# A change to a kernel

A Trainium2 kernel in Tile. Each change is traced through the code before it is run; then its result is given, and at the end why.

## The inputs

From the reference program:

~~~python
D_MODEL = 1024
BATCH = 1
SEQ = 256
DEPTH = 1
DEC_BATCH = 1
DEC_SEQ = 1024
PAST_LEN = 128
N_GROUPS = 4
D_POOL = D_MODEL
D_CONV = D_MODEL
D_FNET = D_MODEL
G_POOL = D_POOL // N_GROUPS
G_FNET = D_FNET // N_GROUPS
POOL_WINDOWS = (2, 4, 8, 16)
CONV_WIDTH = 31
CONV_PAD = CONV_WIDTH // 2
D_FF = 4 * D_MODEL
D_PLE = 256
N_BRANCH = 3
D_IN = D_POOL + 2 * D_CONV + D_FNET + N_BRANCH * D_MODEL
SPLITS = (D_POOL, D_POOL + 2 * D_CONV, D_POOL + 2 * D_CONV + D_FNET)
EPS = 1e-6
kernel_name = "hybrid_pool_conv_fourier_encoder"
_first_inputs = setup_inputs
_narrow_inputs = setup_inputs
~~~

The reference program's inputs, by name, type and shape:

~~~text
x_prompt: float32 [1, 256, 1024]
x_sample: float32 [1, 1024, 1024]
p_prompt: float32 [1, 1, 256, 256]
p_sample: float32 [1, 1, 1024, 256]
norm_mix_g: float32 [1, 1024]
w_in: float32 [1, 1024, 7168]
b_gate: float32 [1, 3072]
pool_w: float32 [1, 4, 256, 256]
pool_scale: float32 [1, 1024]
conv_w: float32 [1, 31, 1024]
conv_b: float32 [1, 1024]
conv_ln_g: float32 [1, 1024]
conv_ln_b: float32 [1, 1024]
conv_out_w: float32 [1, 1024, 1024]
fnet_w: float32 [1, 4, 256, 256]
w_o: float32 [1, 1024, 1024]
norm_ff_g: float32 [1, 1024]
w_ff1: float32 [1, 1024, 4096]
w_ff2: float32 [1, 4096, 1024]
norm_ple_g: float32 [1, 1024]
w_ple_gate: float32 [1, 1024, 1024]
w_ple_proj: float32 [1, 256, 1024]
final_norm_g: float32 [1024]
~~~

## The kernel

This version passes the check below. Parts that the changes do not touch are left out, as marked.

~~~python
from collections import deque
import numpy as np
import concourse.bass as bass
import concourse.tile as tile
from concourse import mybir
F32 = mybir.dt.float32
F32R = mybir.dt.float32r
AF = mybir.ActivationFunctionType
ALU = mybir.AluOpType
P = 128
KT = 8
S = 1024
R = 256
T = S + R
SLOT = 1288
WIDE = 1328
GAP = 15
TAPS = 31
# ... lines 19 to 24 stand in the diff
V_GMIX, V_GFF, V_GPLE, V_GFIN, V_BG, V_PS, V_CB, V_LG, V_LB, V_CWT = 0, 8, 16, 24, 32, 56, 64, 72, 80, 88
NV = V_CWT + KT * TAPS
NEDGE = 4 * 40
NCONST = NV + P + 10 + 1 + 4 + NEDGE
class Weights:
    def __init__(self, nc, pool, units):
        self.nc, self.pool, self.units = nc, pool, units
        self.raw, self.split = {}, {}
        self.loaded = self.prepared = self.at = 0
    def load(self, upto, parts=1):
        todo = []
        while self.loaded < min(upto, len(self.units)):
            i = self.loaded
            if self.units[i][1] is not None:
                self.raw[i] = self.pool.tile([P, 1024], F32, tag="wr", bufs=2, name=f"wr{i}")
                for c in range(0, 1024, 1024 // parts):
                    cols = slice(c, c + 1024 // parts)
                    todo.append(lambda t=self.raw[i][:, cols], src=self.units[i][1][:, cols]:
                                self.nc.sync.dma_start(out=t, in_=src))
# ... lines 44 to 53 left out
    def prepare_parts(self, parts):
        raw = self.raw.pop(self.prepared)
        hi, lo = self.operands()
        for c in range(0, 1024, 1024 // parts):
            cols = slice(c, c + 1024 // parts)
# ... lines 59 to 62 left out
    def operands(self):
        i = self.prepared
        self.prepared += 1
        self.split[i] = tuple(self.pool.tile([P, 1024], F32R, tag=t, bufs=3, name=f"{t}{i}") for t in ("wh", "wl"))
        return self.split[i]
    def prepare(self, upto):
        nc = self.nc
        while self.prepared < min(upto, len(self.units)):
            i = self.prepared
            self.load(i + 1)
            raw = self.raw.pop(i)
            eng = self.units[i][0]
            hi, lo = self.operands()
            if eng in "dq":
                nc.vector.tensor_copy(out=hi, in_=raw)
            else:
                nc.scalar.activation(out=hi, in_=raw, func=AF.Copy)
            (nc.gpsimd if eng in "pq" else nc.vector).tensor_tensor(
                out=lo, in0=raw, in1=hi[:, :].bitcast(F32), op=ALU.subtract)
    def next(self, ahead=2, loads=3):
        i = self.at
        self.at += 1
        self.prepare(i + 1 + ahead)
        self.load(i + loads + ahead)
        return self.split.pop(i)
def trunk_tile(tc, nc, a):
    from contextlib import ExitStack
# ... lines 90 to 101 stand in the diff
    count = [0]
    def slot(tag, dt=F32, name="x"):
        count[0] += 1
        cols = WIDE if tag in "vc" else SLOT
        return bp.tile([P, cols], dt, tag=tag, bufs=BUFS[tag], name=f"{name}{count[0]}")
# ... lines 107 to 118 stand in the diff
    o = NV
    ident = cst[:, o:o + P]
    o += P
    mhalf = cst[:, o:o + 10]
    o += 10
    ones_col = cst[:, o:o + 1]
    o += 1
# ... lines 126 to 130 left out
    def vec(base, i):
        return cst[:, base + i:base + i + 1]
    bg = deque()
    def pump(budget):
        while bg and budget > 0:
            try:
                budget -= next(bg[0])
            except StopIteration:
# ... lines 139 to 150 stand in the diff
    TB = tuple((b, b, n) for b, n in NB)
    def mtile(ps, w, xs, wcs, blocks=TB, xo=0, first=True, last=True):
        for j, (x, wc) in enumerate(zip(xs, wcs)):
            passes(ps, w, x, wc, xo, blocks, first and j == 0, last and j == len(xs) - 1)
    def split(src, tag, name, cols=T, lo_tag=None, eng=dve):
        hi = slot(tag, dt=F32R, name=name + "h")
        lo = slot(lo_tag or tag, dt=F32R, name=name + "l")
# ... lines 158 to 163 stand in the diff
        for _ in token_sums(pc, ss, lo, hi):
            pass
        return rsqrt_of(pc, n)
    def token_sums(pc, ss, lo=0, hi=T):
        for j in range((hi - lo) // P):
            pe.matmul(pc[:, j:j + 1], ss[:, lo + j * P:lo + (j + 1) * P], ones_col, start=True, stop=True)
            yield
    def rsqrt_of(pc, n):
        count[0] += 1
        c = cp.tile([P, 10], F32, tag="cmp", bufs=2, name=f"cmp{count[0]}")
        r = cp.tile([P, 10], F32, tag="cmr", bufs=2, name=f"cmr{count[0]}")
        dve.tensor_scalar(out=c[:, :n], in0=pc[:, :n], scalar1=1.0 / 1024.0, scalar2=EPS,
                          op0=ALU.mult, op1=ALU.add)
        pool.tensor_tensor(out=r[:, :n], in0=c[:, :n], in1=mhalf[:, :n], op=ALU.pow)
        return r
    def token_rows(r, dst, lo=0, hi=T, by_dma=True):
        n = (hi - lo) // P
        if by_dma:
            ps = sm_psum()
            pe.matmul(ps[:n, :P], r[:, :n], ident, start=True, stop=True)
            count[0] += 1
            rt = cp.tile([10, P], F32, tag="cmt", bufs=1, name=f"cmt{count[0]}")
            act.activation(out=rt[:n, :], in_=ps[:n, :P], func=AF.Copy)
            d = dp.tile([1, T], F32, tag=f"rt{count[0]}", name=f"d_rt{count[0]}")
            sp.dma_start(out=d[:, lo:hi].rearrange("o (j p) -> (o j) p", p=P), in_=rt[:n, :])
            sp.dma_start(out=dst[:, lo:hi], in_=d[:, lo:hi].to_broadcast([P, hi - lo]))
            return
        for j0 in range(0, n, 4):
            ps = sm_psum()
            m = min(4, n - j0)
            for j in range(m):
                pe.matmul(ps[:, j * P:(j + 1) * P], r[:, j0 + j:j0 + j + 1].to_broadcast([P, P]), ident,
                          start=True, stop=True)
            act.activation(out=dst[:, lo + j0 * P:lo + (j0 + m) * P], in_=ps[:, :m * P], func=AF.Copy)
    def token_stat(ss, dst, by_dma=True):
        token_rows(token_rsqrt(ss), dst, by_dma=by_dma)
    def stat_steps(ss, dst, k0, k1):
        r = []
        return {k0: lambda: r.append(token_rsqrt(ss)), k1: lambda: token_rows(r[0], dst)}
    w_in = a["w_in"]
    folded = [spill(1024, "wf") for _ in range(8)]
    pool_in = [spill(2048, "wp") for _ in range(3)]
    w_fold = a["w_fold"]
    units = [("d", a["w_proj"][0]), ("d", a["w_proj"][1]), ("d", a["w_fnet"][0]), ("d", w_fold[0]), ("d", w_fold[1])]
    units += [("d", a["w_fnet"][1])] + [("p", w_fold[i]) for i in range(2, 6)] + [("q", w_fold[6]), ("q", w_fold[7])] + [(None, None)] * 2
    units += [("p", pool_in[g][:, n * 1024:(n + 1) * 1024]) for g in (2, 1, 0) for n in (1, 0)]
    units += [("a", w_in[24]), ("a", w_in[25])]
    units += [("a", folded[g]) for g in range(4)]
    units += [("a", a["w_sp"])]
    units += [("a", folded[4 + g]) for g in range(4)]
    for i in range(8):
        units += [("a", w_in[8 + i]), ("a", w_in[i])]
        if i < 7:
# ... lines 217 to 231 stand in the diff
        sp.dma_start(out=t[:, :1024], in_=a["w_pool"][b])
        return t
    PARTS = (slice(0, 512), slice(512, T)), (slice(0, T),)
    pt = []
    halves = W.load(1, 2)
    halves[0]()
    for k in range(2):
        t = slot("q", name="pT")
        for cols in PARTS[k]:
            sp.dma_start(out=t[:, cols], in_=a["pT"][k][:, cols])
        pt.append(t)
        if k == 0:
            halves[1]()
    W.load(2)
    F = []
    for k in range(KT):
        t = slot("F", name="xT")
        sp.dma_start(out=t[:, :T], in_=a["xT"][k])
        F.append(t)
    sp.dma_start(out=cst, in_=a["cst"])
    wpr = pool_raw(0, "s")
    W.load(4)
    rb = row_tile("rb")
    proj_d = spill(8 * T, "proj")
    ph, mw_t, mw_d, X = [], [], [], []
    ss = slot("c", name="ss")
    def square(k):
        if k == 0:
            act.activation(out=ss[:, :T], in_=F[k][:, :T], func=AF.Square)
        else:
            sq = slot("v", name="sq")
# ... lines 263 to 267 left out
    def proj(ps, w, i, k, between=None):
# ... lines 269 to 275 left out
        sp.dma_start(out=proj_d[:, i * T:(i + 1) * T], in_=prj.pop(i)[:, :T])
# ... lines 277 to 291 left out
        for src, h, l, n in ((pm_[:, :512], t[:, :512], t[:, 512:1024], 512),
                             (ps_[:4], mid[0][:4, g * 256:(g + 1) * 256], mid[1][:4, g * 256:(g + 1) * 256], 256)):
# ... lines 294 to 305 left out
    def fold_step(g, h, eng=act):
        w, m = W.next(0, 1), wp[g // 2]
        ps = mm_psum()
# ... lines 309 to 314 left out
        src = ps[:, :1024].rearrange("p (k n j) -> p n k j", n=2, k=4)
        cols = slice(h * 512, (h + 1) * 512)
# ... lines 317 to 332 left out
        sp.dma_start(out=pool_in[g].rearrange("p (n x) -> p n x", n=2)[:, :, cols],
                     in_=st[:, :1024].rearrange("p (n x) -> p n x", n=2))
# ... lines 335 to 338 left out
        hi = slot("R", dt=F32R, name="xnh")
        xnh.append(hi)
        return act.activation(out=hi[:, :T], in_=F[k][:, :T], func=AF.Copy)
    def xn_lo(k, eng=dve):
        lo = slot("R", dt=F32R, name="xnl")
# ... lines 344 to 346 left out
    E = mybir.EngineType
    with tc.manual_schedule(engines={E.PE, E.DVE, E.Activation, E.Pool}):
        steps = W.prepare_parts(2)
# ... lines 350 to 356 left out
        for _ in steps:
# ... lines 358 to 360 left out
        wp = [pool_slots(), None]
        W.prepare(2)
        w = W.next(0, 1)
        pss = [mm_psum(), mm_psum()]
        for k, blocks, inner in ((0, TB[:1], 1), (0, TB[1:], 1), (1, TB, 0)):
            (wh, wl), (xh, xl) = w, ph[k]
            order = [(j, n) for j in range(3) for n in range(2)]
            if not inner:
                order.sort(key=lambda jn: jn[1])
            for j, n in order:
                ww, xx = ((wh, xh), (wl, xh), (wh, xl))[j]
                wc = k * 512 + n * P
# ... lines 373 to 393 left out
        ps = proj_tile(4)
# ... lines 395 to 401 left out
        wp[1] = pool_slots()
# ... lines 403 to 406 left out
        ps = mm_psum()
# ... lines 408 to 410 left out
        ps = mm_psum()
# ... lines 412 to 472 left out
        last = xn_hi(7), xn_lo(7)
# ... lines 474 to 507 left out
    def pooled(i, u):
        win = 1 + i // 2
        e = edge[:, (win - 1) * 40:win * 40]
        s, lo, hi = u, 0, 1304
        bufs = [slot("c", name="w1"), slot("c", name="w2")]
# ... lines 513 to 523 left out
        for c0, c1, e0 in ((8, 16, 0), (1024, 1048, 8), (1288, 1296, 32)):
            dve.tensor_tensor(out=s[:, c0:c1], in0=s[:, c0:c1], in1=e[:, e0:e0 + c1 - c0], op=ALU.mult)
        r = bufs[win % 2]
        for c0, n, o0 in ((8, S, 0), (1040, R, S)):
# ... lines 528 to 532 left out
    def pair(xs, blocks=TB, between=()):
        between = dict(between)
        ws = [W.next(), W.next(1)]
        pss = [mm_psum(), mm_psum()]
        for k in range(len(xs) + 2):
            for n in range(2):
                j = k - 2 * n
                if 0 <= j < len(xs):
                    ins = passes(pss[n], ws[n], xs[j], K8[j], 0, blocks, j == 0, j == len(xs) - 1)
            if k in between:
                with tc.issue_after(ins.ins):
                    between[k]()
        return pss
    inside = {}
    def single():
        w = W.next()
        ps = mm_psum()
        for j in range(KT):
            ins = passes(ps, w, X[j], K8[j], 0, TB, j == 0, j == KT - 1)
            if j in inside:
                with tc.issue_after(ins.ins):
                    inside.pop(j)()
        return ps
    def up_evac(i, ps):
        u = slot("v", name="up")
        for c0, c1 in ((0, 8), (1032, 1040), (1296, 1304)):
# ... lines 559 to 564 left out
        ps = single()
# ... lines 566 to 570 left out
    Z = []
# ... lines 572 to 586 left out
    for i, ps in enumerate(pss_u):
# ... lines 588 to 592 left out
        ps = single()
# ... lines 594 to 611 left out
        for po, xo, n in blocks:
# ... lines 613 to 625 left out
        ps = mm_psum()
        mtile(ps, w, Z, K8, EB)
        u_evac(("e", g), ps, EB, EW)
    wh, wl = W.next()
    dve.tensor_copy(out=wh.rearrange("p (k j) -> p k j", k=KT)[:, :, 4:8],
                    in_=f32(wl.rearrange("p (k j) -> p k j", k=KT)[:, :, 0:4]))
    ps = mm_psum()
# ... lines 633 to 640 left out
        ps = mm_psum()
        mtile(ps, w, Z, K8, OB, xo=EW)
# ... lines 643 to 688 left out
    SW, waiting, free = [], deque(), []
    def swish_splits():
        while free and waiting:
            SW.append(split(C[waiting.popleft()], "R", "sw"))
            yield 1.4
    def layernorm():
# ... lines 695 to 703 left out
        ss = slot("v", name="lss")
        for i in range(8):
# ... lines 706 to 710 left out
            else:
                sq = slot("c", name="lsq")
# ... lines 713 to 715 left out
        rb = row_tile("rb")
# ... lines 717 to 719 left out
        for i in range(8):
# ... lines 721 to 728 left out
            waiting.append(i)
            yield from swish_splits()
    for i in range(8):
        pg = single()
# ... lines 733 to 737 left out
        for c0, c1 in ((0, 8), (520, 527), (655, HV), (HV, HV + 7), (HV + 519, HV + 527), (HV + 655, 2 * HV)):
# ... lines 739 to 755 left out
    def reload(d, tag="s", name="rl", cols=T, dt=F32):
        t = slot(tag, dt=dt, name=name)
        (pool if dt == F32R else sp).dma_start(out=t[:, :cols], in_=d)
        return t
    X = SW
    M = [None] * 8
# ... lines 762 to 795 left out
        for j, pair in enumerate(PAIRS):
# ... lines 797 to 814 left out
    def last_tokens(g, loc, ps):
# ... lines 816 to 826 left out
        last = loc["last"] = cp.tile([P, 8], F32, tag="last", bufs=2, name=f"last{count[0]}")
# ... lines 828 to 837 left out
        eng.tensor_tensor(out=y[:, :T], in0=y[:, :T], in1=gt[:, :T], op=ALU.mult)
# ... lines 839 to 842 left out
    def position_dft(m, loc):
        g, ct = divmod(m, 2)
        gt = reload(gate_d[16 + m])
        ps = mm_psum()
# ... lines 847 to 872 left out
        add = [loc[g]["last"][:, 4 * ct + n:4 * ct + n + 1] for n in range(4)]
# ... lines 874 to 886 left out
    steps = [("conv", 0), ("conv", 1)] + [("pool", 0), ("pool", 1)]
# ... lines 888 to 893 left out
    loc = [{} for _ in range(4)]
    ahead = deque(step_load(*s) for s in steps[:2])
    for n, (kind, m) in enumerate(steps):
        if n + 2 < len(steps):
            ahead.append(step_load(*steps[n + 2]))
        now = ahead.popleft()
        if kind == "pool":
            pool_out(m, *now)
            continue
# ... lines 903 to 907 left out
        if m == 7:
            first = channel_dft(0, loc[0])
            inside.update({0: lambda: (usp_load(), dft_load(0, "R")),
                           1: lambda: dft_load(1, "R"),
                           2: lambda: (dft_load(2, "R"), dft_load(3, "R"))})
            inside.update({k: lambda: next(first) for k in range(4, KT)})
        if m == 0:
            pss = pair(X)
# ... lines 916 to 922 stand in the diff
            pass
        dve.tensor_tensor(out=now[:, :T], in0=ps[:, :T], in1=now[:, :T], op=ALU.mult)
        gated.append((7, now))
        for g in range(3):
            if g < 2:
                m_load(g + 2)
            pos = [position_dft(2 * g + ct, loc) for ct in range(2)]
            chan = channel_dft(g + 1, loc[g + 1])
            for c in "0000C00C1C011C+1C111":
                if c == "+":
                    gate_mult(pool)
                    gate_add()
                else:
                    next(chan if c == "C" else pos[int(c)])
# ... lines 937 to 943 stand in the diff
                gate_add()
# ... lines 945 to 1064 stand in the diff
                             in_=proj_d.rearrange("p (k t) -> p k t", t=T)[:, 4 * h:4 * h + 4, S:T])
    with tc.manual_schedule(engines={E.PE, E.DVE, E.Activation, E.Pool}):
# ... lines 1067 to 1073 stand in the diff
            return t[:, (n % 4) * R:(n % 4 + 1) * R]
        def gate_a(n):
            t = quarter(tk, n)
            dve.tensor_tensor(out=t, in0=pss[n][:, :R], in1=rb2[:, S:T], op=ALU.mult)
            act.activation(out=t, in_=t, func=AF.Sigmoid)
        def gate_b(n):
            i = order[n]
            t = quarter(tk, n)
            h = H[i][:, S:T]
            dve.tensor_tensor(out=t, in0=t, in1=quarter(pj2[i // 4], i), op=ALU.mult)
            dve.tensor_tensor(out=h, in0=h, in1=t, op=ALU.add)
        def gate_c(n, eng, between=lambda: None):
            i = order[n]
            h = H[i][:, S:T]
            sq = wk[:, (1 + n % 4) * R:(2 + n % 4) * R] if n else fs2
            act.activation(out=sq, in_=h, func=AF.Square)
            between()
            if n:
                eng.tensor_tensor(out=fs2, in0=fs2, in1=sq, op=ALU.add)
            act.activation(out=quarter(hy[i // 4], i), in_=h, func=AF.Copy, scale=vec(V_GFIN, i))
        def out_first(i, eng):
            y = H[i][:, :S]
            if eng is dve:
                dve.scalar_tensor_tensor(out=y, in0=y, scalar=vec(V_GFIN, i), in1=rb[:, :S],
                                         op0=ALU.mult, op1=ALU.mult)
            else:
                eng.tensor_tensor(out=y, in0=y, in1=rb[:, :S], op=ALU.mult)
            sp.dma_start(out=a["yT"][i][:, :S], in_=y)
        by_dve = {4: (0, 1), 5: (2,), 6: (3,)}
        by_pool = {4: (4,), 7: (5,)}
        base = W.at
        for n, i in enumerate(order):
            w = kept[i] if i in kept else W.next(0, 1)
            if n == 3:
                r = token_rsqrt(fs, 0, S)
                W.prepare(base + 3)
            if n == 4:
# ... lines 1111 to 1117 stand in the diff
                gate_c(m, pool)
            for k in by_dve.get(n, ()):
                out_first(k, dve)
            if n < 2:
                next(steps)
            if n == 7:
                gate_b(6)
# ... lines 1125 to 1128 left out
            if n == 1:
                next(steps, None)
            if n == 0:
                W.load_into([slot("s", name="wr") for _ in range(2)])
            for k in by_pool.get(n, ()):
                out_first(k, pool)
            if n != 2:
                W.prepare(base + n + 1)
            if 0 < n < 3:
                k = 3 + n
                act.activation(out=H[k][:, :S], in_=H[k][:, :S], func=AF.Copy, scale=vec(V_GFIN, k))
# ... lines 1140 to 1144 left out
        token_rows(r, rb, S, T, by_dma=False)
# ... lines 1146 to 1182 left out
    hi = _round12(t)
# ... lines 1184 to 1189 left out
def _edge_table():
# ... lines 1191 to 1202 left out
    return out.reshape(1, 160)
def _layout(i):
    f = np.float32
    def unit(w, m):
        return w.reshape(KT, P, m, P).transpose(2, 1, 0, 3).reshape(m, P, KT * P)
    out = {}
    out["xT"] = np.ascontiguousarray(np.concatenate([i["x_sample"][0], i["x_prompt"][0]], 0).T).reshape(KT, P, T)
    out["pT"] = np.ascontiguousarray(np.concatenate([i["p_sample"][0, 0], i["p_prompt"][0, 0]], 0).T).reshape(2, P, T)
    w = i["w_in"][0]
    wf = w[:, 3 * 1024:4 * 1024]
    cols = []
    mid = np.zeros((1024, P), f)
    for g in range(4):
        b = wf[:, g * 256:(g + 1) * 256]
        fold = np.zeros((1024, P), f)
        fold[:, 1:] = b[:, :128:-1]
        mid[:, g] = b[:, 128]
        cols += [b[:, :128], fold]
    out["w_in"] = unit(np.concatenate([w[:, 1024:3 * 1024]] + cols + [w[:, 4 * 1024:]], 1), 48)
    out["w_fold"] = w[:, :1024].reshape(2, 512, 4, 2, P).transpose(2, 0, 4, 3, 1).reshape(8, P, 1024)
    out["w_sp"] = unit(mid, 1)[0]
    out["w_conv"] = unit(i["conv_out_w"][0], 8)
# ... lines 1225 to 1231 stand in the diff
    def cols_of(v, n):
        return v.reshape(n, P).T
    cst = [cols_of(i[n], m) for n, m in (
        ("norm_mix_g", 8), ("norm_ff_g", 8), ("norm_ple_g", 8), ("final_norm_g", 8), ("b_gate", 24),
        ("pool_scale", 8), ("conv_b", 8), ("conv_ln_g", 8), ("conv_ln_b", 8))]
    cst.append(i["conv_w"][0].reshape(TAPS, KT, P).transpose(2, 1, 0).reshape(P, KT * TAPS))
    cst += [np.eye(P, dtype=f), np.full((P, 10), -0.5, f), np.ones((P, 1), f),
# ... lines 1239 to 1242 left out
    return {k: np.ascontiguousarray(v, dtype=f) for k, v in out.items()}
def kernel(**inputs):
    import concourse.bacc as bacc
    from concourse.bass_utils import run_bass_kernel_spmd
    arrays = _layout({k: np.asarray(v) for k, v in inputs.items()})
    nc = bacc.Bacc("TRN2", target_bir_lowering=False, num_devices=1)
    aps = {k: nc.dram_tensor(f"in_{k}", v.shape, F32, kind="ExternalInput").ap() for k, v in arrays.items()}
    aps["yT"] = nc.dram_tensor("out_yT", (KT, P, T), F32, kind="ExternalOutput").ap()
    with tile.TileContext(nc) as tc:
        trunk_tile(tc, nc, aps)
    res = run_bass_kernel_spmd(nc, [{f"in_{k}": v for k, v in arrays.items()}], core_ids=[0])
    y = res.results[0]["out_yT"].reshape(1024, T)
    return (np.ascontiguousarray(y[:, S:].T).reshape(1, R, 1024), np.ascontiguousarray(y[:, :S].T).reshape(1, S, 1024))
~~~

## The check

Each version is built for the chip and then run in the instruction-level simulator with its race detector on. The run must end, and the outputs must be finite and agree with the reference within bounds. A version can fail by a data race, a semaphore race, a deadlock, NaN or inf, wrong values, a read of memory that it has not written, or a refusal by the build. The simulator fills memory that was never written with NaN and refuses most reads of bytes that still belong to an earlier tile. Tile gives a tile its slot at its first write; tiles of one tag take their slots in the order in which the code first writes them, while other ready work may be reordered; a deadlock over slots is found when the kernel is built.

## Change 1, to the kernel above

~~~diff
--- before.py
+++ after.py
@@ -19,6 +19,8 @@
 HT = (TAPS + 1) // 2
 HV = 664
 HC = 648
+NH = T // 2
+HB = ((0, 0, 320), (512, 320, 320))
 NB = ((0, 512), (512, 512), (1024, 256))
 EW, OW = 642, 638
 EPS = 1e-6
@@ -90,12 +92,20 @@
     with ExitStack() as ctx:
         _trunk(ctx, tc, nc, a)
 def _trunk(ctx, tc, nc, a):
+    from contextlib import ExitStack
     cp = ctx.enter_context(tc.tile_pool(name="const", bufs=1))
     wp = ctx.enter_context(tc.tile_pool(name="wts", bufs=2))
     bp = ctx.enter_context(tc.tile_pool(name="big", bufs=1))
     dp = ctx.enter_context(tc.tile_pool(name="spill", bufs=1, space=bass.MemoryType.DRAM))
-    pm = ctx.enter_context(tc.tile_pool(name="pm", bufs=2, space=bass.MemoryType.PSUM))
-    pq = ctx.enter_context(tc.tile_pool(name="pq", bufs=2, space=bass.MemoryType.PSUM))
+    psum = {}
+    def psum_pools(stack, n, **pools):
+        psum.clear()
+        for name, (banks, bufs) in pools.items():
+            pool_ = stack.enter_context(tc.tile_pool(name=f"{name}{n}", bufs=bufs, space=bass.MemoryType.PSUM,
+                                                     reuse_waits="tile"))
+            psum[name] = pool_, banks
+    stage_psum = ExitStack()
+    psum_pools(stage_psum, 0, mm=(3, 2), sm=(1, 2))
     ctx.enter_context(tc.manual_schedule(engines={mybir.EngineType.SP}))
     dve, act, pe, pool, sp = nc.vector, nc.scalar, nc.tensor, nc.gpsimd, nc.sync
     BUFS = dict(R=16, F=8, v=2, c=2, q=2, s=3)
@@ -107,12 +117,14 @@
     def spill(cols, name):
         count[0] += 1
         return dp.tile([P, cols], F32, tag=f"{name}{count[0]}", name=f"d_{name}{count[0]}")
+    def psum_tile(tag):
+        count[0] += 1
+        pool_, banks = psum[tag]
+        return pool_.tile([P, 512 * banks], F32, tag=tag, name=f"{tag}{count[0]}")
     def mm_psum():
-        count[0] += 1
-        return pm.tile([P, 1536], F32, tag="mm", name=f"mm{count[0]}")
+        return psum_tile("mm")
     def sm_psum():
-        count[0] += 1
-        return pq.tile([P, 512], F32, tag="sm", name=f"sm{count[0]}")
+        return psum_tile("sm")
     def f32(ap):
         return ap.bitcast(F32)
     cst = cp.tile([P, NCONST], F32, name="cst")
@@ -139,12 +151,12 @@
                 bg.popleft()
     def drain():
         pump(1e9)
-    def passes(ps, w, x, wc, xo, blocks, first, last, between=None):
+    def passes(ps, w, x, wc, xo, blocks, first, last, between=None, resumed=False):
         (wh, wl), (xh, xl) = w, x
         for n, (ww, xx) in enumerate(((wh, xh), (wh, xl), (wl, xh))):
             for po, xb, size in blocks:
                 ins = pe.matmul(ps[:, po:po + size], ww[:, wc:wc + P], xx[:, xo + xb:xo + xb + size],
-                                start=first and n == 0, stop=last and n == 2)
+                                start=first and n == 0, stop=last and n == 2, skip_group_check=resumed)
                 if between:
                     next(between, None)
         return ins
@@ -158,6 +170,16 @@
         act.activation(out=hi[:, :cols], in_=src[:, :cols], func=AF.Copy)
         eng.tensor_tensor(out=lo[:, :cols], in0=src[:, :cols], in1=f32(hi[:, :cols]), op=ALU.subtract)
         return hi, lo
+    def half_operand(src, tag, name, eng=dve):
+        t = slot(tag, dt=F32R, name=name)
+        hi, lo = t[:, :NH], t[:, NH:2 * NH]
+        act.activation(out=hi, in_=src, func=AF.Copy)
+        eng.tensor_tensor(out=lo, in0=src, in1=f32(hi), op=ALU.subtract)
+        return hi, lo
+    def by_blocks(x):
+        return x.rearrange("p (b c) -> p b c", c=NH // 2)
+    def half_of(ps):
+        return ps[:, :1024].rearrange("p (b c) -> p b c", c=512)[:, :, :NH // 2]
     def token_rsqrt(ss, lo=0, hi=T):
         n = (hi - lo) // P
         pc = sm_psum()
@@ -217,15 +239,12 @@
             units += [("a", w_in[26 + 2 * i]), ("a", w_in[27 + 2 * i])]
     units += [("a", w_in[40 + i]) for i in range(8)]
     units += [("d", a["w_conv"][i]) for i in range(8)]
-    units += [("d", a["w_o"][i]) for i in range(8)]
-    for j in range(8):
-        units += [("d", a["w_ff1"][4 * j + i]) for i in range(4)]
-        units += [("d", a["w_ff2"][4 * j + i]) for i in range(4)]
-    units += [("q", a["w_gate"][i]) for i in range(8)] + [("p", a["w_gate"][i]) for i in range(5)]
+    units += [("a", a["w_o"][i]) for _ in range(2) for i in range(8)]
     def row_tile(name):
         count[0] += 1
         return cp.tile([P, T], F32, tag="rb", bufs=1, name=f"{name}_{count[0]}")
-    W = Weights(nc, wp, units)
+    wpool = wp
+    W = Weights(nc, wpool, units)
     K8 = [k * P for k in range(KT)]
     def pool_raw(b, tag):
         t = slot(tag, name="wpr")
@@ -916,7 +935,9 @@
         ps = pss[m] if m < 2 else single()
         if m < 7:
             conv_out(m, ps, now)
-    X = []
+    MG = [[None] * KT, [None] * KT]
+    def merged_split(k, half, eng=dve):
+        MG[half][k] = half_operand(M[k][:, half * NH:half * NH + NH], "R", "mg", eng)
     bs = row_tile("bs")
     with tc.manual_schedule(engines={E.PE, E.DVE, E.Activation, E.Pool}):
         for _ in first:
@@ -937,7 +958,9 @@
             for _ in chan:
                 pass
             if g == 2:
-                X += [split(M[k], "R", "mg", eng=(dve, pool)[k]) for k in range(2)]
+                for k in range(2):
+                    for half in range(2):
+                        merged_split(k, half, (dve, pool)[k])
             next(pos[1])
             gate_mult(pool)
             if g < 2:
@@ -945,120 +968,387 @@
         pos = [position_dft(6 + ct, loc) for ct in range(2)]
         for _ in range(6):
             next(pos[0])
-        X += [split(M[2], "R", "mg")]
+        merged_split(2, 0)
+        merged_split(2, 1)
         gate_add()
         next(pos[0])
         gate_mult(pool)
         for _ in range(6):
             next(pos[1])
-        X += [split(M[3], "R", "mg")]
+        merged_split(3, 0)
+        merged_split(3, 1)
         gate_add()
         next(pos[1])
         gate_mult(pool)
         for k in range(4, KT):
             if k > 5:
                 gate_add()
-            X.append(split(M[k], "R", "mg"))
+            merged_split(k, 0)
+        for k in range(4, KT):
+            merged_split(k, 1)
     H = [None] * 8
-    ss = None
-    def square_sum(i, ss, h, lo=0, hi=T, tag="v", sq_tag="q"):
-        if ss is None:
-            ss = slot(tag, name="hss")
-            act.activation(out=ss[:, lo:hi], in_=h[:, lo:hi], func=AF.Square)
-        else:
-            sq = slot(sq_tag, name="hsq")
-            act.activation(out=sq[:, lo:hi], in_=h[:, lo:hi], func=AF.Square)
-            dve.tensor_tensor(out=ss[:, lo:hi], in0=ss[:, lo:hi], in1=sq[:, lo:hi], op=ALU.add)
-        return ss
-    def scaled_split(h, g, name):
-        hi = slot("R", dt=F32R, name=name + "h")
-        lo = slot("R", dt=F32R, name=name + "l")
-        act.activation(out=hi[:, :T], in_=h[:, :T], func=AF.Copy, scale=g)
-        dve.scalar_tensor_tensor(out=lo[:, :T], in0=h[:, :T], scalar=g, in1=f32(hi[:, :T]),
-                                 op0=ALU.mult, op1=ALU.subtract)
-        return hi, lo
-    def h_evac(i, ps):
-        nonlocal ss
-        x = reload(a["xT"][i])
-        H[i] = slot("F", name="h")
-        dve.tensor_tensor(out=H[i][:, :T], in0=ps[:, :T], in1=x[:, :T], op=ALU.add)
-        ss = square_sum(i, ss, H[i])
-    for i, ps in enumerate(pair(X)):
-        h_evac(i, ps)
-    for i in range(2, 8):
-        h_evac(i, single())
-    X = [scaled_split(H[k], vec(V_GFF, k), "hn") for k in range(KT)]
+    HALF = (slice(0, NH), slice(NH, T))
+    h_d = [spill(T, "h") for _ in range(KT)]
+    def half_square(ss, h, half, first):
+        cols = HALF[half]
+        if first:
+            act.activation(out=ss[:, cols], in_=h[:, cols], func=AF.Square)
+            return
+        sq = slot("q", name="hsq")
+        act.activation(out=sq[:, :NH], in_=h[:, cols], func=AF.Square)
+        dve.tensor_tensor(out=ss[:, cols], in0=ss[:, cols], in1=sq[:, :NH], op=ALU.add)
+    def residual(i, half):
+        x = slot("s", name="x")
+        sp.dma_start(out=x[:, :NH], in_=a["xT"][i][:, HALF[half]])
+        return x
+    def h_evac(i, half, ps, x):
+        cols = HALF[half]
+        if half == 0:
+            H[i] = slot("F", name="h")
+        dve.tensor_tensor(out=by_blocks(H[i][:, cols]), in0=half_of(ps), in1=by_blocks(x[:, :NH]), op=ALU.add)
+        act.dma_start(out=h_d[i][:, cols], in_=H[i][:, cols])
+        half_square(ss, H[i], half, i == 0)
+    def normed(k, half):
+        cols = HALF[half]
+        dve.scalar_tensor_tensor(out=H[k][:, cols], in0=H[k][:, cols], scalar=vec(V_GFF, k), in1=rb[:, cols],
+                                 op0=ALU.mult, op1=ALU.mult)
+    OPS = {n: [None] * 4 for n in ("B11", "B21", "B22", "T1", "T2", "T3", "T4")}
+    ss = slot("c", name="hss")
+    with tc.manual_schedule(engines={E.PE}):
+        for half in range(2):
+            pss, ws, xs = [], [], []
+            for i in range(8):
+                xs.append(residual(i, half))
+                if i < 2:
+                    ws.append(W.next())
+                    pss.append(mm_psum())
+                    if i == 0:
+                        continue
+                    for k in range(10):
+                        for n in range(2):
+                            j = k - 2 * n
+                            if 0 <= j < KT:
+                                passes(pss[n], ws[n], MG[half][j], K8[j], 0, HB, j == 0, j == KT - 1)
+                    for n in range(2):
+                        h_evac(n, half, pss[n], xs[n])
+                else:
+                    w = W.next()
+                    ps = mm_psum()
+                    for j in range(KT):
+                        passes(ps, w, MG[half][j], K8[j], 0, HB, j == 0, j == KT - 1)
+                    h_evac(i, half, ps, xs[i])
+                if half and i == 1:
+                    rb = row_tile("rb")
+                    r = token_rsqrt(ss, 0, NH)
+                if half and i == 2:
+                    token_rows(r, rb, 0, NH)
+                if half and i >= 3:
+                    for k in {3: (0, 4), 4: (1, 5), 5: (2, 6), 6: (3, 7)}.get(i, ()):
+                        normed(k, 0)
+                        OPS["B21" if k > 3 else "B11"][k % 4] = half_operand(H[k][:, HALF[0]], "R", "xn")
+        stage_psum.close()
+        stage_psum = ExitStack()
+        psum_pools(stage_psum, 1, z=(2, 4))
+        z_psum = lambda: psum_tile("z")
+        t_d = {n: spill(16 * NH, n.lower()) for n in OPS}
+        ring = [0]
+        def weight_split(src):
+            ring[0] += 1
+            t = wpool.tile([P, 1024], F32R, tag=("wh", "wl")[ring[0] % 2], bufs=3, name=f"wx{ring[0]}")
+            hi, lo = t[:, :512], t[:, 512:]
+            act.activation(out=hi, in_=src, func=AF.Copy)
+            dve.tensor_tensor(out=lo, in0=src, in1=f32(hi), op=ALU.subtract)
+            return hi, lo
+        def pair_raw(i):
+            if i == 0:
+                r = [slot("v", name="wr") for _ in range(2)]
+            else:
+                count[0] += 1
+                r = [wpool.tile([P, 1024], F32, tag="wr", bufs=2, name=f"wr{count[0]}_{n}") for n in range(2)]
+            for n in range(2):
+                sp.dma_start(out=r[n][:, :1024], in_=a["w_ff1"][i + 16 * n])
+            return [r[n // 2][:, (n % 2) * 512:(n % 2 + 1) * 512] for n in range(4)]
+        def add(out, x, y, op=ALU.add):
+            dve.tensor_tensor(out=out, in0=x, in1=y, op=op)
+        def pair_weights(i):
+            a11, a12, a21, a22 = pair_raw(i)
+            w = {}
+            def make(n):
+                if n == "P1":
+                    w[n] = weight_split(a11)
+                elif n == "P2":
+                    w[n] = weight_split(a12)
+                elif n == "P5":
+                    add(a21, a21, a22)
+                    w[n] = weight_split(a21)
+                    add(a11, a21, a11, ALU.subtract)
+                    add(a21, a22, a11, ALU.subtract)
+                elif n == "P6":
+                    w[n] = weight_split(a11)
+                elif n == "P7":
+                    w[n] = weight_split(a21)
+                elif n == "P3":
+                    add(a12, a12, a11, ALU.subtract)
+                    w[n] = weight_split(a12)
+                else:
+                    w[n] = weight_split(a22)
+                return w[n]
+            return make
+        SECOND = {"P1": "B11", "P2": "B21", "P3": "B22", "P4": "T4", "P5": "T1", "P6": "T2", "P7": "T3"}
+        OPEN = ("P1", "P2", "P5")
+        sequence = [(int(s[1]), "P" + s[0]) for s in "10 20 11 21 50 60 51 70 61 30 71 40 31 41".split()]
+        sequence += [(i, n) for i in range(2, 16) for n in ("P1", "P5", "P6", "P2", "P7", "P3", "P4")]
+        makers, made = {}, deque()
+        prepared = 0
+        def prepare(upto):
+            nonlocal prepared
+            while prepared < min(upto, len(sequence)):
+                i, n = sequence[prepared]
+                if i not in makers:
+                    makers[i] = pair_weights(i)
+                made.append(makers[i](n))
+                prepared += 1
+        Z, S_, out_x, out_y = {}, {}, {}, {}
+        def square_relu(out, x):
+            dve.scalar_tensor_tensor(out=out, in0=x, scalar=0.0, in1=x, op0=ALU.max, op1=ALU.mult)
+        def keep(n, i, x):
+            sp.dma_start(out=t_d[n][:, i * NH:(i + 1) * NH], in_=x)
+        def evacuate(i, n):
+            z = Z[i, "P5" if n in ("P5", "P3") else "P2" if n == "P2" else "P1"]
+            if n == "P1":
+                out_x[i] = slot("s", name="hx")
+                act.activation(out=by_blocks(out_x[i][:, :NH]), in_=half_of(z), func=AF.Copy)
+            elif n == "P2":
+                x = out_x[i][:, :NH]
+                add(by_blocks(x), half_of(z), by_blocks(x))
+                square_relu(x, x)
+                keep("B11", i, x)
+            elif n == "P5":
+                out_y[i] = slot("q" if i % 2 else "s", name="hy")
+                act.activation(out=by_blocks(out_y[i][:, :NH]), in_=half_of(z), func=AF.Copy)
+            elif n == "P6":
+                act.activation(out=by_blocks(out_x[i][:, NH:T]), in_=half_of(z), func=AF.Copy)
+            elif n == "P7":
+                y = out_y[i][:, :NH]
+                add(by_blocks(y), half_of(z), by_blocks(y))
+                square_relu(y, y)
+                keep("B22", i, y)
+            elif n == "P3":
+                x = out_x[i][:, NH:T]
+                add(by_blocks(x), half_of(z), by_blocks(x))
+                square_relu(x, x)
+            else:
+                b11, b12, b22, b21 = (t[:, c] for t in (out_x[i], out_y[i]) for c in HALF)
+                act.activation(out=by_blocks(b21), in_=half_of(z), func=AF.Relu)
+                act.activation(out=b21, in_=b21, func=AF.Square)
+                t = slot("F", name="ht")
+                t1, t2 = t[:, :NH], t[:, NH:T]
+                add(t1, b12, b11, ALU.subtract)
+                keep("T1", i, t1)
+                add(b12, b22, b12, ALU.subtract)
+                keep("T3", i, b12)
+                add(t2, b22, t1, ALU.subtract)
+                keep("T2", i, t2)
+                keep("B21", i, b21)
+                add(b11, b21, t2, ALU.subtract)
+                keep("T4", i, b11)
+        def product(i, n, w, between=()):
+            if n in OPEN:
+                Z[i, n] = z_psum()
+            z = Z[i, "P5" if n in ("P5", "P3") else "P2" if n == "P2" else "P1"]
+            for k in range(4):
+                passes(z, w, OPS[SECOND[n]][k], k * P, 0, HB, n in OPEN and k == 0, k == 3, resumed=n not in OPEN)
+                if k in between:
+                    between[k]()
+            evacuate(i, n)
+        def second_sums():
+            nonlocal stat_ps, r
+            stat_ps = z_psum()
+            for _ in token_sums(stat_ps, ss, NH, T):
+                pass
+            r = rsqrt_of(stat_ps, 5)
+        def second_rows():
+            for j in range(5):
+                c = 512 + j * P if j < 4 else P
+                pe.matmul(stat_ps[:, c:c + P], r[:, j:j + 1].to_broadcast([P, P]), ident, start=True, stop=True)
+            act.activation(out=rb[:, NH:NH + 512], in_=stat_ps[:, 512:1024], func=AF.Copy)
+            act.activation(out=rb[:, NH + 512:T], in_=stat_ps[:, P:2 * P], func=AF.Copy)
+            q = [(H[k][:, :NH], H[k][:, NH:T], H[k + 4][:, :NH], H[k + 4][:, NH:T]) for k in range(4)]
+            for k in range(4):
+                normed(k, 1)
+                b11, b12, b21, b22 = q[k]
+                add(b11, b12, b11, ALU.subtract)
+                OPS["T1"][k] = half_operand(b11, "R", "xn")
+            for k in range(4):
+                normed(k + 4, 1)
+                b11, b12, b21, b22 = q[k]
+                add(b11, b22, b11, ALU.subtract)
+                OPS["T2"][k] = half_operand(b11, "R", "xn")
+            for k in range(4):
+                b11, b12, b21, b22 = q[k]
+                add(b12, b22, b12, ALU.subtract)
+                OPS["T3"][k] = half_operand(b12, "v" if k < 2 else "c", "xn")
+                add(b21, b21, b11, ALU.subtract)
+            for k in range(4):
+                OPS["B22"][k] = half_operand(q[k][3], "F", "xn")
+            for k in range(4):
+                OPS["T4"][k] = half_operand(q[k][2], "F" if k else "q", "xn")
+        stat_ps = None
+        AHEAD = 5
+        for at, (i, n) in enumerate(sequence):
+            prepare(at + 1 + AHEAD)
+            hooks = {0: {3: second_sums}, 1: {2: second_rows}}.get(at, {})
+            product(i, n, made.popleft(), hooks)
+        SUMS = (("P1", "B11", 0, 0), ("P6", "T2", 0, 1), ("P7", "T3", 1, 1), ("P4", "T4", 1, 0),
+                ("P2", "B21", 0, 0), ("P5", "T1", 1, 1), ("P3", "B22", 0, 1))
+        S2, S3 = {}, {}
+        steps2 = [(p, tp) for p in range(7) for tp in range(8)]
+        def block(i, j, tp, t=None):
+            if t is None:
+                count[0] += 1
+                t = wpool.tile([P, 1024], F32, tag="wr", bufs=2, name=f"wr{count[0]}")
+            sp.dma_start(out=t, in_=a["w_ff2"][(i * 2 + j) * 8 + tp])
+            return t
+        raws2, ops2 = deque(), deque()
+        def load2(n):
+            p, tp = steps2[n]
+            name, second = SUMS[p][:2]
+            raw = {}
+            raw["t"] = slot("s", name="tr")
+            sp.dma_start(out=raw["t"][:, :T], in_=t_d[second][:, tp * T:(tp + 1) * T])
+            if name == "P1":
+                raw["a"] = block(0, 0, tp)
+                S3[tp] = block(1, 0, tp, slot("R", name="s3")[:, :1024])
+            elif name != "P7":
+                raw["a"] = block(*{"P6": (1, 1), "P4": (1, 1), "P2": (0, 1), "P5": (0, 0), "P3": (0, 1)}[name], tp)
+            raws2.append(raw)
+        def prepare2(n):
+            p, tp = steps2[n]
+            name = SUMS[p][0]
+            raw = raws2.popleft()
+            x = [half_operand(raw["t"][:, c], "vc"[n % 2], "tx") for c in HALF]
+            w = raw.get("a")
+            if name == "P1":
+                add(S3[tp], w, S3[tp], ALU.subtract)
+            elif name == "P6":
+                t = S2[tp] = slot("R", name="s2")[:, :1024]
+                add(t, w, S3[tp], ALU.subtract)
+                w = t
+            elif name == "P7":
+                w = S3.pop(tp)
+            elif name == "P5":
+                add(w, S2[tp], w)
+            elif name == "P3":
+                add(w, w, S2.pop(tp), ALU.subtract)
+            count[0] += 1
+            hi, lo = (wpool.tile([P, 1024], F32R, tag=t, bufs=3, name=f"{t}f{count[0]}") for t in ("wh", "wl"))
+            act.activation(out=hi, in_=w, func=AF.Copy)
+            dve.tensor_tensor(out=lo, in0=w, in1=f32(hi), op=ALU.subtract)
+            ops2.append((x, (hi, lo)))
+        loaded2 = prepared2 = 0
+        ss = row_tile("hss")
+        XP = [[None] * KT, [None] * KT]
+        def scaled_half(k, half):
+            t = slot("R", dt=F32R, name="hp")
+            hi, lo = t[:, :NH], t[:, NH:T]
+            h, g = H[k][:, HALF[half]], vec(V_GPLE, k)
+            act.activation(out=hi, in_=h, func=AF.Copy, scale=g)
+            dve.scalar_tensor_tensor(out=lo, in0=h, scalar=g, in1=f32(hi), op0=ALU.mult, op1=ALU.subtract)
+            XP[half][k] = hi, lo
+        for n, (p, tp) in enumerate(steps2):
+            name, _, oh, th = SUMS[p]
+            while loaded2 < min(n + 3, len(steps2)):
+                load2(loaded2)
+                loaded2 += 1
+            while prepared2 < min(n + 2, len(steps2)):
+                prepare2(prepared2)
+                prepared2 += 1
+            if p == 0 and 1 < tp < 6:
+                for k in (2 * tp - 4, 2 * tp - 3):
+                    H[k] = slot("F", name="h")
+                    sp.dma_start(out=H[k][:, :T], in_=h_d[k])
+            x, w = ops2.popleft()
+            if tp == 0 and name in OPEN:
+                Z = [z_psum() for _ in range(4)]
+            for m in range(4):
+                for t in range(2):
+                    passes(Z[m], w, x[t], t * 512 + m * P, 0, HB, tp == 0 and t == 0 and name in OPEN,
+                           tp == 7 and t == 1, resumed=name not in OPEN)
+                if tp == 7:
+                    h = by_blocks(H[4 * oh + m][:, HALF[th]])
+                    add(h, half_of(Z[m]), h)
+                    if name in ("P2", "P5", "P3"):
+                        half_square(ss, H[4 * oh + m], th, (name, m) == ("P5", 0))
+            if p == 4 and tp == 7:
+                for k in range(4, KT):
+                    half_square(ss, H[k], 0, False)
+            if p == 5 and tp < 4:
+                scaled_half(tp, 0)
+                scaled_half(4 + tp, 0)
+            if p == 6 and tp < 4:
+                scaled_half(4 + tp, 1)
+        for k in range(4):
+            scaled_half(k, 1)
+        stage_psum.close()
+    psum_pools(ctx, 2, mm=(3, 2), sm=(1, 2))
+    units = [("q", a["w_gate"][i]) for i in (0, 1, 2, 3, 4, 5, 6, 7, 0, 1)]
+    W = Weights(nc, wpool, units + [("p", a["w_gate"][i]) for i in range(2, 7)])
+    rb2 = slot("v", name="rb2")
+    kept = {}
+    fs = slot("q", name="fs")
+    def gate_product(ps, w, blocks):
+        for k in range(KT):
+            for n, (wn, xn) in enumerate(((0, 0), (0, 1), (1, 0))):
+                for po, half, xo, size in blocks:
+                    pe.matmul(ps[:, po:po + size], w[wn][:, K8[k]:K8[k] + P], XP[half][k][xn][:, xo:xo + size],
+                              start=k == 0 and n == 0, stop=k == KT - 1 and n == 2)
+    def first_gate(i, ps, pj, blocks, lo, hi):
+        t = slot("s", name="pg")
+        for po, half, xo, m in blocks:
+            c = half * NH + xo
+            dve.tensor_tensor(out=t[:, c:c + m], in0=ps[:, po:po + m], in1=rb2[:, c:c + m], op=ALU.mult)
+        act.activation(out=t[:, lo:hi], in_=t[:, lo:hi], func=AF.Sigmoid)
+        yield
+        dve.tensor_tensor(out=t[:, lo:hi], in0=t[:, lo:hi], in1=pj[:, lo:hi], op=ALU.mult)
+        dve.tensor_tensor(out=H[i][:, lo:hi], in0=H[i][:, lo:hi], in1=t[:, lo:hi], op=ALU.add)
+        yield
+        fresh = [c for c in ((lo, min(hi, NH)), (max(lo, NH), hi)) if c[0] < c[1] and started.isdisjoint({c[1]})]
+        for c0, c1 in fresh:
+            started.add(c1)
+            act.activation(out=fs[:, c0:c1], in_=H[i][:, c0:c1], func=AF.Square)
+        rest = [c for c in ((lo, min(hi, NH)), (max(lo, NH), hi)) if c[0] < c[1] and c not in fresh]
+        if not rest:
+            yield
+            return
+        lo, hi = rest[0][0], rest[-1][1]
+        sq = slot("q", name="hsq")
+        act.activation(out=sq[:, lo:hi], in_=H[i][:, lo:hi], func=AF.Square)
+        yield
+        dve.tensor_tensor(out=fs[:, lo:hi], in0=fs[:, lo:hi], in1=sq[:, lo:hi], op=ALU.add)
     rb = row_tile("rb")
-    stat = stat_steps(ss, rb, 2, 4)
-    ss = None
-    XP = []
-    for j in range(8):
-        hid = []
-        pss = pair(X, between=stat) if j == 0 else []
-        for i in range(4):
-            if j == 0 and i < 2:
-                ps = pss[i]
-            else:
-                ps = single()
-            t = slot("s", name="ff")
-            dve.scalar_tensor_tensor(out=t[:, :T], in0=ps[:, :T], scalar=0.0, in1=rb, op0=ALU.max, op1=ALU.mult)
-            act.activation(out=t[:, :T], in_=t[:, :T], func=AF.Square)
-            hi = slot(("v", "v", "c", "c")[i], dt=F32R, name="hh")
-            lo = slot(("q", "q", "s", "s")[i], dt=F32R, name="hl")
-            act.activation(out=hi[:, :T], in_=t[:, :T], func=AF.Copy)
-            dve.tensor_tensor(out=lo[:, :T], in0=t[:, :T], in1=f32(hi[:, :T]), op=ALU.subtract)
-            hid.append((hi, lo))
-        for q in range(4):
-            w = W.next()
-            pss2 = [mm_psum(), mm_psum()]
-            for ks in ((0, 1), (2, 3)) if q == 0 else ((0, 1, 2, 3),):
-                for n in range(2):
-                    mtile(pss2[n], w, [hid[k] for k in ks], [k * 256 + n * P for k in ks],
-                          first=ks[0] == 0, last=ks[-1] == 3)
-            for n in range(2):
-                h = H[2 * q + n]
-                dve.tensor_tensor(out=h[:, :T], in0=h[:, :T], in1=pss2[n][:, :T], op=ALU.add)
-                if j == 7:
-                    XP.append(scaled_split(h, vec(V_GPLE, 2 * q + n), "hp"))
-                    ss = square_sum(2 * q + n, ss, h, tag="s", sq_tag="R" if q < 3 else "q")
-    rb2 = slot("v", name="rb2")
-    stat = stat_steps(ss, rb2, 2, 4)
-    kept = {}
-    fs = None
-    def first_gate(i, ps, pj):
-        nonlocal fs
-        t = slot("s", name="pg")
-        for po, xo, m in TB[:2]:
-            dve.tensor_tensor(out=t[:, xo:xo + m], in0=ps[:, po:po + m], in1=rb2[:, xo:xo + m], op=ALU.mult)
-        act.activation(out=t[:, :S], in_=t[:, :S], func=AF.Sigmoid)
-        yield
-        dve.tensor_tensor(out=t[:, :S], in0=t[:, :S], in1=pj[:, :S], op=ALU.mult)
-        dve.tensor_tensor(out=H[i][:, :S], in0=H[i][:, :S], in1=t[:, :S], op=ALU.add)
-        yield
-        sq = slot("q", name="hsq")
-        act.activation(out=sq[:, :S], in_=H[i][:, :S], func=AF.Square)
-        yield
-        if fs is None:
-            fs = sq
-        else:
-            dve.tensor_tensor(out=fs[:, :S], in0=fs[:, :S], in1=sq[:, :S], op=ALU.add)
-    pss = pair(XP, TB[:2], stat)
-    for i in range(8):
+    started = set()
+    A_, B_ = ((0, 0, 0, 320), (512, 0, 320, 320)), ((1024, 1, 0, S - NH),)
+    turns = [(i, A_, 0, NH) for i in range(2)] + [(i, A_ + B_, 0, S) for i in range(2, 8)]
+    turns += [(i, B_, NH, S) for i in range(2)]
+    halves = []
+    for n, (i, blocks, lo, hi) in enumerate(turns):
         pj = slot("s", name="pj")
-        act.dma_start(out=pj[:, :S], in_=proj_d[:, i * T:i * T + S])
-        if i < 2:
-            ps = pss[i]
-        else:
-            w = W.next() if i < 7 else W.next(0, 4)
-            if i > 4:
-                kept[i] = w
-            ps = mm_psum()
-            mtile(ps, w, XP, K8, TB[:2])
-        steps = first_gate(i, ps, pj)
-        if i < 7:
+        act.dma_start(out=pj[:, lo:hi], in_=proj_d[:, i * T + lo:i * T + hi])
+        last = n == len(turns) - 1
+        w = W.next(0, 4) if last else W.next()
+        if n > 6:
+            kept[i] = w
+        ps = mm_psum()
+        gate_product(ps, w, blocks)
+        if n == 0:
+            token_rows(token_rsqrt(ss, 0, NH), rb2, 0, NH)
+        if n == 1:
+            token_rows(token_rsqrt(ss, NH, T), rb2, NH, T)
+        steps = first_gate(i, ps, pj, blocks, lo, hi)
+        if not last:
             for _ in steps:
                 pass
-        if i == 3:
+        if n == 3:
             pj2 = [slot("c", name="pj") for _ in range(2)]
             for h in range(2):
                 sp.dma_start(out=pj2[h][:, :4 * R].rearrange("p (k t) -> p k t", t=R),
@@ -1067,7 +1357,7 @@
         next(steps)
         wk = slot("v", name="wk")
         tk = slot("s", name="tk")
-        order = (7, 6, 5, 0, 1, 2, 3, 4)
+        order = (1, 0, 7, 2, 3, 4, 5, 6)
         fs2 = wk[:, :R]
         pss = {}
         def quarter(t, n):
@@ -1111,7 +1401,7 @@
                 hy = [slot("q", name="hy") for _ in range(2)]
                 token_rows(r, rb, 0, S, by_dma=False)
             pss[n] = mm_psum()
-            mtile(pss[n], w, XP, K8, ((0, S, R),))
+            gate_product(pss[n], w, ((0, 1, S - NH, R),))
             if n > 1:
                 gate_b(n - 2)
             for m in {4: (0, 1)}.get(n, (n - 3,) if n > 4 else ()):
@@ -1225,7 +1515,7 @@
     out["w_o"] = unit(i["w_o"][0], 8)
     out["w_ff1"] = unit(i["w_ff1"][0], 32)
     out["w_gate"] = unit(i["w_ple_gate"][0], 8)
-    out["w_ff2"] = i["w_ff2"][0].reshape(8, 4, P, 4, 256).transpose(0, 3, 2, 1, 4).reshape(32, P, 1024)
+    out["w_ff2"] = i["w_ff2"][0].reshape(2, 8, 2, P, 2, 512).transpose(4, 0, 1, 3, 2, 5).reshape(32, P, 1024)
     out["w_proj"] = i["w_ple_proj"][0].reshape(2, P, 2, 512).transpose(2, 1, 0, 3).reshape(2, P, 1024)
     for name, src in (("w_pool", i["pool_w"][0]), ("w_fnet", i["fnet_w"][0])):
         out[name] = src.reshape(2, 2, 2, P, 256).transpose(0, 3, 1, 2, 4).reshape(2, P, 1024)
~~~

### Trace

1. The diff, hunk by hunk.
 - Constants: `NH = 640`, and `HB`, which puts 320 columns at PSUM offset 0 and 320 at offset 512.
 - PSUM pools become a dict: stage 0 `mm=(3,2), sm=(1,2)`, stage 1 `z=(2,4)`, stage 2 mm/sm again, with `reuse_waits="tile"`.
 - `passes` gains `resumed`, passed as `skip_group_check`.
 - New helpers `half_operand`, `by_blocks`, `half_of`.
 - Units: `w_o` twice on "a"; ff1, ff2 and gate units are removed; `wpool = wp`.
 - `merged_split` replaces `X`.
 - ff1 and ff2 become two-by-two Strassen-Winograd products of seven, with spills `t_d` and `h_d`.
 - The gate stage is reworked with `turns`, and `order` is changed.
 - `_layout` permutes `w_ff2`.

2. PSUM space. Stage 0 holds 3·2 + 1·2 = 8 banks, stage 1 holds 2·4 = 8, and stage 2 holds 8. `stage_psum.close()` precedes each reopening, so the pools never coexist. `half_of` reads `ps[:, :1024]`, blocks of 512, first 320 of each; `HB` writes exactly 0..319 and 512..831. Each matmul stays in one bank.

3. Does a resumed accumulation keep its partial sum? P1 opens z with `start` at k == 0 in both banks. P6 and P4 pass `first=False`, so they add where the bits are set. Each z owns two whole banks, so no other group clears them. The hardware allows reading the partial sum between products when synchronised, and Tile tracks that.

4. The ff1 algebra. Rows of A are weight halves: `pair_raw(i)` loads unit i and 16+i, columns 0..511 being k 0..3 and 512.. being k 4..7. So a11, a12 are unit i, and a21, a22 are unit 16+i. B11 = H[0..3] first half, B21 = H[4..7] first half, B12 and B22 the second-half columns.
 - P5: a21 becomes a21+a22 = S1. Then a11 := S1−a11 = S2. Then `add(a21, a22, a11, ALU.subtract)` gives a22−S2 = a11−a21 = S3. P3: a12−S2 = S4.
 - Operands: T1 = B12−B11, T2 = B22−T1, T3 = B22−B12, T4 = B21−T2 (here `add(b21, b21, b11, subtract)`).
 - Winograd: U2 = P1+P6; U3 = U2+P7 with P7 = S3·T3; C21 = U3−A22·(T2−B21) = U3+A22·T4; C22 = U3+P5; C12 = U2+P5+S4·B22.

5. The evacuation is checked against that.
 - P1: out_x first half = P1; P2: adds its own z, giving C11, to B11.
 - P5: out_y first half = P5. P6: z = P1+P6 = U2, copied to out_x second half.
 - P7: z is keyed "P1", so z = U3; y = U3+P5 = C22. P3: z is keyed "P5", so z = P5+P3, and x = U2+P5+P3 = C12. P4: z = U3+P4 = C21.
 The order must include P5 before P7, P6 before P3 and P7, P7 before P4, P1 before P2, and P1 and P5 before everything resumed. The sequence "10 20 11 21 50 60 51 70 61 30 71 40 31 41" for i=0 reads P1 P2 P5 P6 P7 P3 P4, and for i=1 the same. For later i: P1, P5, P6, P2, P7, P3, P4. P2 after P6 uses out_x first half while P6 writes the second half: disjoint.

6. The weight order must match `make`. P5 turns a11 into S2, so P1 must precede P5, and P2 must be split before P3 alters a12. Both hold. P6 uses a11 = S2; P7 uses a21 = S3; P3 uses S4; P4 uses a22. All follow P5.

7. Weight raws: i=0 uses the two "v" slots, i≥1 two "wr" slots of bufs 2. i=1's P1 is third in the sequence; i=2 begins at position 14, when `pair_raw(2)` takes both wr slots after i=1's P4 was prepared as 13. That is sequential. Slot "v" is then needed by T3: `half_operand(b12, "v" if k < 2 else "c")`. That first write comes in `second_rows`, hook at at=1, k=2. By then prepare(2+5=7) has made 7 entries: 10 20 11 21 50 60 51. For i=0, the raws are still due for P7 (entry 7), P3 and P4 (entry 11).

8. Does T3 block on "v" then? a11 is r[0] first half, a12 r[0] second half, a21 and a22 r[1]. At at=1 the i=0 raws are read later by entries 7, 9, 11. T3's k=0 act copy and subtract are emitted on act and dve at at=1, inside `second_rows`. The manual schedule here is only PE (`engines={E.PE}`) plus SP; ACT and DVE are left to the scheduler and may be reordered. The slot for T3 k=0 waits for the release of wr[0], whose last reader is entry 9 (P3). `weight_split` of entry 9 is DVE/ACT work, and its own wh/wl slot needs earlier products to finish.

9. Run that chain. The `weight_split` ring: each takes one of 6 slots, alternating wl, wh. Entry e needs the slot of entry e−6 released by its product. Entry 9 needs entry 3's product (P2, i=1), entry 11 needs entry 5's product (P6, i=0, operand T2). T2 needs only "R" slots. T3 first appears in entry 7 (P7, i=0). So entry 9 waits on product 3 (B21), entry 11 on product 5, none on T3. With ACT and DVE reorderable, v frees without T3. Among wh/wl, R and v here, Tile's tag-order rule orders only tiles of one tag, and each keeps its order. The question closes without a cycle on these lines.

10. Slots "c": `ss` (hss) holds one c slot. T3 k=2,3 need both. Its last reader is `second_sums` at at=0, already emitted. "q": OPS T4[0] takes one q permanently through ff1; `out_y` for odd i takes q with bufs 2: one slot left, so odd i's serialise, i=1 then i=3. "s": out_x every i, out_y even i, 3 slots. i=0 takes hx, hy; i=1 takes hx (third); i=2 hx waits for i=0's P4 evacuation. i=2's P1 comes after 40 in PE order, so that finishes. Code order in s: hx0, hx1, hy0, matching the sequence "10 20 11 21 50": three slots. hy1 is q.

11. "F": H holds 8 F slots. B22 k=0..3 goes into F, and T4 k=1..3 into F: 7 slots, with "ht" using the eighth. The slots are freed as H[0..7] lose their readers. B22[k] reads q[k][3] = H[k+4] second half; B22[0] needs a free F slot, which is H[0], whose last reads are b11, b12 for T1, T2, T3. T3[0] is `half_operand(b12,…)`, and T4 reads H[4..7]'s b21. So H[0..3] are free for B22[0..3]. For T4[1..3], H[4..7] are needed: T4[0] goes to q and reads H[4], which then frees H[4] (its B22 read done too); T4[1] takes it and reads H[5]; T4[2] takes H[5]; T4[3] takes H[6]; "ht" takes H[7]. Consistent. H[0]'s release also waits on the T3 reads, which wait on v, which waits on entries 9 and 11; none need B22 (entry 9's product does, its split does not).

12. "R" (16): MG holds 16 at stage start. B11, B21 take 8 during the half=1 w_o pass, at i=3..6, while MG[1] is still in use. MG[0] (8 tiles) frees after half 0's last product. R's first-write order follows MG[0][0],MG[1][0], …; release is per tile, and 8 are free. T1 and T2 take 8 more, MG[1]'s slots. B11, B21, T1, T2 = 16. Fits. `normed` on k 0..3 and 4..7 covers all eight.

13. Row statistics: `ss[:, 0:NH]` complete after half 0; `token_rsqrt(ss,0,NH)` at i=1 of half 1. `token_rows` writes `rb[:, 0:640]` through DRAM before `normed`. Second half: z is [P,1024]; `second_sums` writes columns 0..4, then `second_rows` writes 512..1023 and 128..255. Start in bank 0 clears bits over columns 0..4, but data stays and has been read. z bufs=4: P1(0), stat, P2(0), P1(1), P2(1): `stat_ps` is allocated within product 0, released after its evacuation. The live tiles P1(0), stat, P2(0), P1(1) are four; P2(1) takes P2(0)'s slot or stat's. Then P5(0) next, P5(1): P1(0), P1(1), P5(0), P5(1) = 4. Fits. Steady i≥2: P1, P5, P2.

14. Stage ff2. `w_ff2` index is (i·2+j)·8+tp, with i the output half, j the hidden half, 256 hidden rows per tp. Hidden unit 2tp+t sits at `t_d[..][:, tp*T:(tp+1)*T]`, two NH tiles, and w columns t·512+m·128. Agrees. Names: P1 block(0,0)=A11; S3 = A11−A21; P6 = A22−S3 = S2; P7 = S3; P4 A22; P2 A12; P5 = A11+S2 is A21+A22 = S1; P3 = A12−S2. The in-place `add(w, S2[tp], w)` is exact overlap.

15. ff2 sums: for (P1,0,0): Z at P1 into C11; P6 adds U2 to C12; P7 adds U3 to C22; P4 adds C21; then P2 to C11; P5 opens, adds to C22 and then P3 cumulates P5+P3 into C12. All equal Winograd. C21 = U3+P4 at oh=1, th=0. Squares: C11 after P2, C21 at p==4 afterwards, C22 at P5 with first m=0 opening the second half, C12 at P3. First half opening: is `ss[:, :NH]` opened? `half_square(ss, H, th, (name, m) == ("P5", 0))` is False for ("P2", 0). So P2 m=0 does `ss[:, :640] += sq` on the fresh `ss = row_tile("hss")`.

16. Is anything else writing that `ss` first? `row_tile` makes a new [P,T] tile of tag "rb", bufs 1, whose slot last held ff1's `rb`. Its first write in the code is this DVE add, reading `ss[:, :NH]` as `in0`. Steps 0..31 (P1, P6, P7, P4) call no `half_square`, since their names are outside `("P2","P5","P3")`. Check p: SUMS order P1, P6, P7, P4, P2, so P2 is p = 4, before P5 at p = 5. No memset or copy initialises the half. The read meets bytes still belonging to the earlier `rb` tile.

17. Remaining places, briefly. S3 and S2 take 8 R each, 16, and "hp" needs P7's S3 gone by p == 5: fine. `order` (1,0,7,2..) uses `kept` from n>6, i.e. 7, 0, 1: agrees. In the gate stage `fs` opens by `started` with c1 of 640 and 1024: both covered.

18. Weighing. Algebra, PSUM and slots trace clean; the riskiest slot chain (v in T3) closes. The first `half_square` of the first-half columns accumulates onto a never-written `ss`, on every schedule. The forecast is a refused read of bytes of another tile (or unwritten), met before any value comparison.

Verdict before the run: it reads memory that it has not written, or goes out of bounds (chance of passing: 6 in 100).

### Result

The version read memory that it had not written, or went out of bounds.

~~~text
RuntimeError: Attempt to read data for sbuf tensor hss_748_12443 (id: 897) accessed memory that's potentially conflicting with
  - rb_575_8324 (line 245, 
~~~

## Trying a fix

Steps 15 and 16 already found this. `hss_748_12443` is the `ss` row tile, and `rb_575_8324` is ff1's `rb`, the earlier holder of the one "rb" slot. Line 245 is `row_tile`'s return line, and the message is cut there. The P2 square at m 0 must open columns 0 to 639.

~~~diff
--- before.py
+++ after.py
@@ -1279,5 +1279,5 @@
                     add(h, half_of(Z[m]), h)
                     if name in ("P2", "P5", "P3"):
-                        half_square(ss, H[4 * oh + m], th, (name, m) == ("P5", 0))
+                        half_square(ss, H[4 * oh + m], th, (name, m) in (("P2", 0), ("P5", 0)))
             if p == 4 and tp == 7:
                 for k in range(4, KT):
~~~

P2 at m 0 now writes the first half of `ss` by ACT, and P5 at m 0 the second; the other fourteen squares add to one or the other. No tile or slot is added, and one "q" tile fewer is taken. The earlier run had built and reached P2, so the remaining risk is wrong values, which that run never came to compare, or a fault further on, in the rest of P2, in P5, P3 or the reworked gate, which was never executed. Its slots and `fs` coverage trace clean. Chance of passing: 87 in 100.

The patched version passed the check.

The run confirms that a writing P2 square closes the refused read, and that P5, P3 and the reworked gate end with values in bounds; the patched version was not run on a chip. This is a cure: the bytes are now written before any add reads them. It adds no ordering and gives up no part of the change. The printed lines show no other half left unopened.

## Why change 1 failed

A new tile brings no zeros, however many slots its tag has, so, with no memset or copy ahead of it, the first call on each column range has to write the range without reading it, and `half_square` does so only when its last argument is true. Before the change `square_sum` tested `if ss is None`, so the first square in program order always filled the tile. A chip would be harmed too (not run): the sum would start from the old per-token `rb` values, giving finite but wrong statistics for the gate.

The trace in hindsight. The forecast made before the run was right. Step 15 noticed that `("P2", 0)` gets False, and step 16 decided it by finding the earlier `rb` in the slot; the result confirms that holder by name.

One statement is false. Step 11 says of H[0] "whose last reads are b11, b12 for T1, T2, T3"; its last read is `add(b21, b21, b11, ALU.subtract)`, which makes T4 in the loop of T3. The step's conclusion stands, because that add is emitted before `OPS["B22"][k]` is made.

The slot chain of steps 8 to 11 is borne out by the patched version, which builds and runs with the same lines.

To carry over. When a change splits an accumulator into column ranges or reorders the calls that feed it, find the first call for each range in program order and check that it writes the range without reading it.
